# A change to a kernel

A Trainium2 kernel in raw Bass. Each change is traced through the code before it is run; then its result is given, and at the end why.

## The inputs

From the reference program:

~~~python
D_MODEL = 2048
BATCH = 1
SEQ = 256
DEPTH = 1
MLA_HEADS = 8
MLA_Q_RANK = 512
MLA_KV_RANK = 512
MLA_NOPE_DIM = 128
MLA_ROPE_DIM = 64
MLA_V_DIM = 128
MLA_WIDTH = MLA_HEADS * MLA_V_DIM
MLA_IN = MLA_Q_RANK + MLA_KV_RANK + MLA_ROPE_DIM
ROPE_THETA = 10000.0
Q_BLOCK = 128
RWKV_HEAD = 64
RWKV_HEADS = 16
RWKV_WIDTH = RWKV_HEADS * RWKV_HEAD
DECAY_RANK = 96
ICLR_RANK = 96
RWKV_SIZES = [RWKV_WIDTH, RWKV_WIDTH, RWKV_WIDTH, DECAY_RANK, DECAY_RANK, ICLR_RANK, ICLR_RANK]
RWKV_IN = sum(RWKV_SIZES)
GN_EPS = 64e-5
NORM_EPS = 1e-6
IN_SIZES = [MLA_IN, RWKV_IN, MLA_WIDTH, RWKV_WIDTH, D_MODEL, D_MODEL]
D_IN = sum(IN_SIZES)
_first_inputs = first_inputs
_narrow_inputs = first_inputs
PLE_DIM = 256
CONV_WIDTH = 31
HEAD_DIM = D_MODEL // 16
CONV_HEADS = 8
POOL_GROUPS = 4
FOURIER_HEADS = 4
CONV_DIM = CONV_HEADS * HEAD_DIM
POOL_DIM = POOL_GROUPS * HEAD_DIM
FOURIER_DIM = FOURIER_HEADS * HEAD_DIM
MIX_DIM = CONV_DIM + POOL_DIM + FOURIER_DIM
LN_EPS = 1e-5
def setup_inputs(seed=0):
    out = dict(first_inputs(seed))
    for name, value in second_inputs(seed + 1).items():
        if name != "x":
            out[name + "_2"] = value
    for name, value in third_inputs(seed + 2).items():
        if name != "x":
            out[name + "_3"] = value
    return out
def setup_inputs(seed=0):
    import zlib
    import numpy as np
    out = dict(_drawn_inputs(seed))
    spreads = {}
    factors = {}
    for name, (base, spread) in spreads.items():
        noise = np.random.default_rng([zlib.crc32(name.encode()), seed]).standard_normal(out[name].shape)
        drawn = base * np.exp(spread * noise) if base else spread * noise
        out[name] = __import__('jax').numpy.asarray(drawn.astype(out[name].dtype))
    for name, factor in factors.items():
        out[name] = (out[name] * factor).astype(out[name].dtype)
    return out
~~~

## The kernel

This version passes the check below. Parts that the changes do not touch are left out, as marked.

~~~python
from contextlib import ExitStack
import numpy as np
import concourse.bass as bass
from concourse import mybir
F32 = mybir.dt.float32
F32R = mybir.dt.float32r
I32 = mybir.dt.int32
ACT = mybir.ActivationFunctionType
ALU = mybir.AluOpType
AX = mybir.AxisListType
P = 128
T = 256
D = 2048
DC = D // P
COLS = 512
KPS = 4
SLOT = KPS * COLS
# ... lines 18 to 41 left out
STREAM = [
# ... lines 43 to 46 left out
    ("w_out2", 4, 4), ("ffn2", 4, 22), ("down2", 16, 4),
# ... lines 48 to 56 left out
def slot0(stage, j=0):
    return FIRST[stage][0] + FIRST[stage][1] * j
# ... lines 59 to 61 left out
ADA_RUNS = [16, 24, 32, 24]
# ... lines 63 to 65 left out
ADA_FIRST = [sum(ADA_RUNS[:k]) for k in range(len(ADA_RUNS))]
ADA_AT = []
# ... lines 68 to 73 left out
SPLIT = [("qa", "z"), ("br_rwkv", "w_out"), ("w_out2", "down3")]
# ... lines 75 to 103 left out
def offsets(items, at=0):
# ... lines 105 to 119 left out
    def give(self, ins, sem, by=1):
        self.n[sem.name] = self.n.get(sem.name, 0) + by
        ins.then_inc(sem, by)
    def wait(self, sem, more=0):
# ... lines 124 to 133 left out
GROUPS = [
# ... lines 135 to 137 left out
    ("conv_in", 4, (0, 1)), ("pool_in", 1, (0,)), ("four_in", 1, (1,)), ("w_out2", 4, (1, 0)),
    ("ffn2", 22, (0, 1)), ("ple_gate", 4, (0,)), ("down2", 4, (1,)),
# ... lines 140 to 157 left out
def build_program(nc, a):
# ... lines 159 to 162 left out
    def S(name):
        if name not in sems:
            sems[name] = ctx.enter_context(nc.semaphore(name))
        return sems[name]
    ring_at = -(-nc.sbuf_base // 32) * 32
    ring = sb("ring", [P, RING, SLOT])
    ring_parts = nc.alloc_sbuf_tensor_at("ring_parts", [P, RING, SLOT], F32R, offset=ring_at)
# ... lines 170 to 180 left out
    W = sb("work", [P, WORK])
    PS = ctx.enter_context(nc.psum_tensor("ps", [P, 8, 512], F32))
    def w(at, *shape):
        n = int(np.prod(shape))
        v = W[:, at:at + n]
        names = "abcde"[:len(shape)]
        if len(shape) == 1:
            return v
        return v.rearrange(f"p ({' '.join(names)}) -> p {' '.join(names)}", **{k: s for k, s in zip(names[1:], shape[1:])})
    def own(name, at, *shape, dt=F32R):
        return nc.alloc_sbuf_tensor_at(name, [P, *shape], dt, offset=work_at + 4 * at)[:]
    def con(name, n, at=0):
# ... lines 193 to 200 left out
    w_used = S("w_used")
    read_out = [S("read_out0"), S("read_out1")]
# ... lines 203 to 205 left out
    G = w(14336, 32, T)
# ... lines 207 to 220 left out
    HI_1, H1_HI = own("ring_hi1", 18432, 4, SLOT // 2), own("h1_hi", 22528, DC, T)
# ... lines 222 to 230 left out
    at = 22528
# ... lines 232 to 265 left out
    X_HI, X_LO = own("x_hi", 22528, DC, T), own("x_lo", 26624, DC, T)
    GU, GU2, GU3 = w(30720, 4, T), w(31744, 4, T), own("gu", 32768, 4, T, dt=F32)
    P2, P2_HI, P2_LO = w(33792, 2, T), own("p_hi", 34304, 2, T), own("p_lo", 33792, 2, T)
    BROW = w(20736, 2 * COLS)
    HI = own("ring_hi", 35504, 4, SLOT // 2)
    Q_SB, K_SB, V_SB = w(4096, 8, T), w(6144, 8, T), w(8192, 2, WIDTH)
    Q_DS, K_DS, K_IX = w(10240, 8, T), w(12288, T), w(12544, 2, T)
    V_DS, W_IX, Q_IX = w(13056, 2, P), w(13312, 2, IDX_HEADS), w(13376, 8, T)
    SBB = w(15424, 4, 4, TRI)
    ROT = CON[:, N_3:N_3 + 4 * T].rearrange("p (c t) -> p c t", t=T)
    TURN, TURNI, ANG = w(30720, 4, T), w(30720, 4, T).bitcast(I32), w(31744, 4, T)
    TURN_IX, TURN_DS = w(8192, 4, T), w(17472, 4, T)
    REL = w(25664, 4, TRI)
    LG, PTR = [w(25664, 4, TRI), w(21568, 4, TRI)], [w(27200, 4, TRI), w(23104, 4, TRI)]
    SCORE, LEFT, SBIAS = w(29760, TRI), w(30144, TRI), w(30528, TRI)
    TOP, SM3 = w(30912, 8), w(30920, 64)
    O3, O3_LO = w(31008, DC, T), own("o3_lo", 31008, DC, T)
    SQ3 = w(15424, DC, T)
    NORM3 = w(4096, DC, T)
    HS_HI = own("hs_hi", 21568, DC, T)
    HID3_HI, HID3_LO = own("hid3_hi", 4096, FF3_CHUNKS, T), own("hid3_lo", 15360, FF3_CHUNKS, T)
    H3_HI, H3_LO = own("h3_hi", 26624, DC, T), own("h3_lo", 0, DC, T)
    UP3 = w(30720, 8, T + 2)
    UC = own("uc", 32784, 8, T, dt=F32)
    GSIG = UP3[:, 0:4, 2:T + 2]
    SQF, OUT = w(0, DC, T), w(26624, DC, T)
# ... lines 292 to 298 stand in the diff
    @block.sync
    def _(sp):
        for k in range(4):
            sp.dma_start(X[:, 4 * k:4 * k + 4, :], a["x"][:, 4 * k:4 * k + 4, :]).then_inc(S(f"x_loaded{k}"), 16)
        for k in range(RING):
            sp.dma_start(ring[:, k, :], a["weights"][k]).then_inc(loaded[k], 16)
        with sp.Fori(0, (SLOTS - RING) // RING) as i:
            for k in range(RING):
                sp.wait_ge(w_used, i * RING + k + 1)
                sp.dma_start(ring[:, k, :],
                             a["weights"][bass.ds(i * RING + RING + k, 1), :, :].rearrange("a p n -> (a p) n"))\
                    .then_inc(loaded[k], 16)
        for n in range(SLOTS - SLOTS % RING, SLOTS):
            sp.wait_ge(w_used, n - RING + 1)
            sp.dma_start(ring[:, n % RING, :], a["weights"][n]).then_inc(loaded[n % RING], 16)
        for k in range(4):
            sp.wait_ge(S("out_ready"), k + 1)
            sp.dma_start(a["out"][:, 4 * k:4 * k + 4, :], OUT[:, 4 * k:4 * k + 4, :]).then_inc(S("out_stored"), 16)
        sp.wait_ge(S("out_stored"), 64)
    @block.tensor
    def _(pe):
        t = Tally(pe)
        mm = pe.matmul
        def weights(n, i=None, step=0):
            v = 16 * (n // RING + 1)
            pe.wait_ge(loaded[n % RING], v if i is None else v + i * (16 * step // RING))
            return ring[:, n % RING, :]
        def banks_free(name, j, i=None, step=0):
            p, n = PAIR[name, j]
            if n > 1:
                pe.wait_ge(read_out[p], n - 1 if i is None else n - 1 + i * step)
            return 2 * p
        def by_feature(n, per, rhs, b, i=None, step=0, k0=0, last=None, tiles=4, ready=None, base=0):
            last = k0 + per * KPS if last is None else last
            for s in range(per):
                ws = weights(n + s, i, step).rearrange("p (k c) -> p k c", k=KPS)
                ks = [k for k in range(KPS) if k0 + s * KPS + k < last]
                for k in ks:
                    kc = k0 + s * KPS + k
                    if ready is not None:
# ... lines 339 to 352 left out
        def by_parts(n, per, hi, lo, b, i=None, step=0, k0=0, last=None, ks=range(KPS), late=None, ready=None):
            last = k0 + per * len(ks) if last is None else last
            for s in range(per):
                e = SPLIT_AT[n + s]
                if late is not None and s == per - 1:
                    pe.wait_ge(S("hid_ready"), late)
                w_lo = ring_parts[:, (n + s) % RING, :].rearrange("p (k c) -> p k c", k=KPS)
                for half in range(2):
                    v = 2 * e + half + 1
                    pe.wait_ge(S("lo_ready"), v if i is None else v + i * 2 * step)
                    w_hi = high_ring(n + s)[:, 2 * (e % 2) + half, :].rearrange("p (k c) -> p k c", k=KPS // 2)
                    for k in range(KPS // 2):
# ... lines 365 to 369 left out
                        if ready is not None:
# ... lines 371 to 712 left out
        by_parts(slot0("w_out2"), 4, mix_hi, mix_lo, banks_free("w_out2", 0), ready=READY["mix"])
        pe.wait_ge(S("rooted"), t.value(S("sum_ready")))
        for j in range(1, 4):
            by_parts(slot0("w_out2", j), 4, mix_hi, mix_lo, banks_free("w_out2", j))
# ... lines 717 to 725 left out
        with pe.Fori(0, 11) as i:
            for j in range(2):
                by_parts(slot0("ffn2", j), 4, x_hi, x_lo, banks_free("ffn2", j, i, 1), i, 8, ready=READY["x1"] if j == 0 else None)
# ... lines 729 to 907 left out
    def _(act):
# ... lines 909 to 913 left out
        def group_done(name, j, i=None, step=0):
            n = used(name, j)
            act.wait_ge(w_used, n if i is None else n + i * step)
        def bank2(p):
            return PS[:, 2 * p:2 * p + 2, :].rearrange("p b n -> p (b n)")
        def split(first, count, i=None, step=0):
            for n in range(first, first + count):
                e = SPLIT_AT[n]
                r = 0 if i is None else i * step
                act.wait_ge(loaded[n % RING], 16 * (n // RING + 1) + (0 if i is None else i * (16 * step // RING)))
                for half in range(2):
                    if e >= 2:
                        if half == 0:
                            act.wait_ge(S("half_used"), e - 1 + r)
                        else:
                            act.wait_ge(w_used, SPLIT_SLOTS[e - 2] + 1 + r)
                    A(high_ring(n)[:, 2 * (e % 2) + half, :], ring[:, n % RING, half * (SLOT // 2):(half + 1) * (SLOT // 2)], ACT.Copy)\
                        .then_inc(S("hi_ready"), 1)
        def silu_row(run):
            act.wait_ge(S("c_loaded"), 16 * run + 16)
            A(ADA[run][2], ADA[run][1], ACT.Sigmoid).then_inc(S("sig_ready"), 1)
# ... lines 935 to 950 left out
        silu_row(0)
        split(a1 + 4, 1)
        for k, (nm, dst) in enumerate((("qa", QA), ("kva", KVA))):
            group_done(nm, 0)
            p, n = PAIR[nm, 0]
            A(dst.rearrange("p c t -> p (c t)"), bank2(p), ACT.Copy).then_inc(read_out[p], 1)
# ... lines 957 to 993 left out
        for j in range(2):
# ... lines 995 to 1001 left out
            A(SG1.rearrange("p c t -> p (c t)"), bank2(p), ACT.Sigmoid).then_inc(S("sig_ready"), 1)
            if j == 0:
                split(a1 + 43, 2)
        silu_row(1)
# ... lines 1006 to 1009 left out
        act.nop().then_inc(S("qraw_copied"), 1)
        for nm, dsts in (("q_nope", QN), ("k_nope", KN), ("v_mla", VM)):
            for j in range(2):
# ... lines 1013 to 1016 left out
                else:
                    A(dsts[:, 4 * j:4 * j + 4, :].rearrange("p c t -> p (c t)"), bank2(p), ACT.Copy)\
# ... lines 1019 to 1022 left out
        act.nop().then_inc(S("mla_ready"), 1)
        for hd in range(HEADS + 1):
# ... lines 1025 to 1032 left out
            if hd >= 1:
# ... lines 1034 to 1038 left out
                if g in (3, 7):
# ... lines 1040 to 1043 left out
                    A(SG1.rearrange("p c t -> p (c t)"), bank2(p), ACT.Sigmoid).then_inc(S("sig_ready"), 1)
# ... lines 1045 to 1049 left out
        with act.Fori(0, PAIRS) as i:
# ... lines 1051 to 1063 left out
            for d in range(2):
                A(SV[64:128, 4 * d:4 * d + 4, 0, 0:CH], tv[64:128, :, 0:CH], ACT.Copy)
                ins = A(SV[0:64, 4 * d:4 * d + 4, 1, CH:P], tv[0:64, :, CH:P], ACT.Copy)
            t.give(ins, S("vt_read"))
            t.wait(S("prep_cs"), 1)
            t.give(A(EP, CSUM, ACT.Exp, scale=-KAPPA), S("exps_ready"))
            t.give(A(EN, CSUM, ACT.Exp, scale=KAPPA), S("exps_ready"))
            t.give(A(EM, EM, ACT.Exp, scale=-KAPPA), S("exps_ready"))
            for d in range(2):
                t.wait(S("bkt_mm"), 1)
                for hh in range(2):
                    t.give(A(BKT[:, d, hh, :, :].rearrange("p a b -> p (a b)"), PS[:, 6 + hh, :], ACT.Copy), S("bkt_read"))
                t.wait(S("xy_mm"), 1)
                t.give(A(XY[:, d, 0, :, :].rearrange("p a b -> p (a b)"), PS[:, 5, :], ACT.Copy), S("x_init"))
            for l in range(2, 7):
                for d in range(2):
                    t.wait(S("xy_mm"), 1)
                    t.give(A(XY[:, d, 0].rearrange("p a b -> p (a b)"), PS[:, 3 + 3 * d, :], ACT.Copy), S("xy_ready"))
                if l < 6:
                    for d in range(2):
                        t.wait(S("yt_mm"), 1)
                        t.give(A(XY[:, d, 1].rearrange("p a b -> p (a b)"), PS[:, 4 + 3 * d, :], ACT.Copy), S("yt_ready"))
            t.wait(S("y_mm"), 1)
            act.wait_ge(S("const_loaded"), 32)
            t.give(A(RR_[:, bass.ds(i, 1), :].rearrange("p a t -> p (a t)"), PS[:, 2, 0:T], ACT.Copy), S("y_stored"))
            group_done("gates", 0, i, 4)
# ... lines 1090 to 1095 stand in the diff
        act.dma_start(X[:, :, :], a["x"]).then_inc(S("x_loaded0"), 16)
        act.wait_ge(S("gn_centred"), 1)
        A(w(31296, 2048), RR_.rearrange("p c t -> p (c t)"), ACT.Square).then_inc(S("gn_squared"), 1)
        act.wait_ge(S("gn_mm"), 2)
        A(w(33344, 2048), PS[:, 4:8, :].rearrange("p b n -> p (b n)"), ACT.Sqrt, bias=con("eps", 1, 1), scale=1.0 / CH)\
            .then_inc(S("gn_rooted"), 1)
        silu_row(2)
        sb_, so = slot0("br_rwkv"), slot0("w_out")
        split(sb_, 2)
        act.wait_ge(S("y_rwkv_ready"), 1)
        for k in range(2):
            A(ZR_HI[:, 4 * k:4 * k + 4, :], Z[:, 8 + 4 * k:12 + 4 * k, :], ACT.Copy).then_inc(S("hb_ready"), 1)
        for j in range(4):
            split(sb_ + 2 + 2 * j, 2)
            act.wait_ge(S("merged_ready"), j + 1)
            A(M1_HI[:, 4 * j:4 * j + 4, :], M1[:, 4 * j:4 * j + 4, :], ACT.Copy).then_inc(S("hb_ready"), 1)
        for j in range(4):
            split(so + 2 + 4 * j, 4 if j < 3 else 2)
            group_done("w_out", j)
            p, n = PAIR["w_out", j]
            t.give(A(SQ[:, 4 * j:4 * j + 4, :].rearrange("p c t -> p (c t)"), bank2(p), ACT.Square), S("squared"))
            A(O1[:, 4 * j:4 * j + 4, :].rearrange("p c t -> p (c t)"), bank2(p), ACT.Copy).then_inc(read_out[p], 1)
        root(4, 0, 1.0 / D, 0)
        def mean(bank, k, n):
            t.wait(S("sum_ready"), 1)
            t.give(A(STD[:, k, :], PS[:, bank, 0:T], ACT.Copy, scale=1.0 / n), S("rooted"))
# ... lines 1122 to 1135 left out
        for nm, dst in (("pool_in", PTM), ("four_in", FTM)):
            group_done(nm, 0)
            p, n = PAIR[nm, 0]
            A(dst.rearrange("p a b -> p (a b)"), bank2(p), ACT.Copy).then_inc(read_out[p], 1)
            act.wait_ge(read_out[p], n)
            act.nop().then_inc(S("ptm_copied"), 1)
# ... lines 1142 to 1145 left out
        A(PL.rearrange("p a b -> p (a b)"), bank2(2), ACT.Copy).then_inc(S("pooled_copied"), 1)
# ... lines 1147 to 1149 left out
        split(slot0("w_out2"), 1)
# ... lines 1151 to 1157 left out
        A(ZF.rearrange("p a b -> p (a b)"), bank2(2), ACT.Copy).then_inc(S("pooled_copied"), 1)
        split(slot0("w_out2") + 1, 1)
        mix_parts(12, 4, 2)
        split(slot0("w_out2") + 2, 1)
# ... lines 1162 to 1165 left out
        split(slot0("w_out2") + 3, 1)
        mix_parts(4, 4, 3)
        for j in range(4):
            split(slot0("w_out2") + 4 + 2 * j, 2)
            for k in range(4 * j, 4 * j + 4):
                A(X[:, k, :], X[:, k, :], ACT.Identity, bias=par("b_out", k), scale=ALPHA).then_inc(S("x_biased"), 1)
            if j == 1:
                silu_row(3)
# ... lines 1174 to 1176 left out
        split(slot0("w_out2") + 12, 6)
# ... lines 1178 to 1184 left out
        for k in range(DC):
            act.wait_ge(S("scaled"), k + 1)
            A(X_HI[:, k, :], PRE[:, k, :], ACT.Identity, bias=par("ln1_b", k))
            A(X[:, k, :], PRE[:, k, :], ACT.Identity, bias=par("ln1_b", k)).then_inc(S("x1_ready"), 1)
        with act.Fori(0, 11) as i:
            for j in range(2):
                split(slot0("ffn2", j) + 2, 4, i, 8)
                if j == 0:
                    group_done("ffn2", 0, i, 8)
                    A(GU.rearrange("p c t -> p (c t)"), bank2(0), ACT.Sigmoid).then_inc(S("ffn_sig"), 1)
        for j in range(4):
            split(slot0("down2", j) + 2, 4)
            act.wait_ge(w_used, slot0("down2", j) + 4)
            A(GU.rearrange("p c t -> p (c t)"), bank2(0), ACT.Sigmoid).then_inc(read_out[0], 1)
# ... lines 1199 to 1202 left out
        for k in range(DC):
            act.wait_ge(S("scaled"), DC + k + 1)
# ... lines 1205 to 1209 left out
        def modulated(n, shift, hi):
            for k in range(DC):
                act.wait_ge(S("scaled"), (2 + n) * DC + k + 1)
# ... lines 1213 to 1225 left out
        def copied(name, j, dst):
            group_done(name, j)
            p, _n = PAIR[name, j]
            A(dst.rearrange("p c t -> p (c t)"), bank2(p), ACT.Copy).then_inc(read_out[p], 1)
# ... lines 1230 to 1267 left out
        def sb_store(q):
            copied("v_q", 2 * q + 1, Q_DS[:, 4 * q:4 * q + 4, :])
            act.wait_ge(S("sb_mm"), 3 * q + 3)
            A(O3[:, 4 * q:4 * q + 4, :].rearrange("p c t -> p (c t)"), bank2(2), ACT.Copy).then_inc(S("sb_stored"), 1)
# ... lines 1272 to 1301 left out
        for q in range(2):
            act.wait_ge(S("ds_mm"), 5 + q)
            o = O3[:, 8 + 4 * q:12 + 4 * q, :]
            A(o.rearrange("p c t -> p (c t)"), bank2(2 - 2 * q), ACT.Copy).then_inc(S("ds_stored"), 1)
# ... lines 1306 to 1322 left out
        with act.Fori(0, 11) as i:
            for j in range(2):
                split(slot0("ffn3", j) + (2 if j == 0 else 3), 4 if j == 0 else 3, i, 8)
                group_done("ffn3", j, i, 8)
                act.wait_ge(S("hid3_full") if j == 0 else S("up_used"), i + 1)
                A(UP3[:, 4 * j:4 * j + 4, 2:T + 2], PS[:, 2 * j:2 * j + 2, :].rearrange("p b (c t) -> p (b c) t", t=T), ACT.Copy)\
                    .then_inc(read_out[j], 1)
                if j == 0:
                    split(slot0("ffn3") + 6, 1, i, 8)
                    act.wait_ge(S("gate_conv"), i + 1)
                    A(GSIG, UC[:, 0:4, :], ACT.Sigmoid).then_inc(S("ffn_sig"), 1)
        def final_gain(j):
            for k in range(4 * j, 4 * j + 4):
                ins = A(OUT[:, k, :], X[:, k, :], ACT.Copy, scale=par("fin_g", k))
            ins.then_inc(S("out_scaled"), 1)
        for j in range(4):
            split(slot0("down3", j) + 2, 11 if j < 3 else 9)
            act.wait_ge(S("x3_part"), 5 + j)
            t.give(A(SQF[:, 4 * j:4 * j + 4, :], X[:, 4 * j:4 * j + 4, :], ACT.Square), S("squared"))
            if j < 3:
                final_gain(j)
        root(4, 0, 1.0 / D, 0)
        final_gain(3)
    @block.gpsimd
    def _(gp):
        t = Tally(gp)
# ... lines 1349 to 1360 stand in the diff
        fetch_modulations(0)
        gp.wait_ge(S("stage_free"), 1)
        fetch_row(1)
        fetch_modulations(1)
        gp.wait_ge(S("q_rotated"), 1)
        gp.wait_ge(S("kk_summed"), 2)
        gp.memset(AK.rearrange("p a b -> p (a b)"), 0.0).then_inc(S("rw_zeroed"), 1)
        gp.wait_ge(S("ada_used"), ADA_FIRST[2])
        gp.memset(w(31296, 33024 - 31296), 0.0).then_inc(S("rw_zeroed"), 1)
        with gp.Fori(0, PAIRS) as i:
            gp.wait_ge(S("stage_free"), i + 1)
            gp.nop()
            for dst, src in ((RC, RR_), (KC, KK_), (NC_, NKK)):
                gp.tensor_copy(dst, src[:, bass.ds(i, 1), :].rearrange("p a t -> p (a t)"))
            gp.tensor_copy(PP, PR[:, bass.ds(PAR["pair"] + i * 8, 8)])
            gp.tensor_copy(VD, VV_[:, bass.ds(i, 1), :].rearrange("p a (c s) -> p (a c) s", s=CH).unsqueeze(2)
                           .broadcast_to([P, 4, 2, CH])).then_inc(S("staged"), 1)
            gp.wait_ge(S("const_loaded"), 32)
            gp.wait_ge(S("rb_ready"), i + 1)
            gp.tensor_copy(KK_[:, bass.ds(i, 1), :].rearrange("p a t -> p (a t)"), RB).then_inc(S("rb_stored"), 1)
            gp.wait_ge(S("rb_stored"), i + 1)
        gp.wait_ge(S("pair_done"), PAIRS + 1)
        gp.wait_ge(S("y_stored"), PAIRS)
        fetch_row(2)
# ... lines 1385 to 1392 stand in the diff
    @block.vector
    def _(v):
        t = Tally(v)
        tt, ts, stt = v.tensor_tensor, v.tensor_scalar, v.scalar_tensor_tensor
        def step(ins):
            t.give(ins, S("v_step"))
            v.wait_ge(S("v_step"), t.value(S("v_step")))
        def add_chunks(src, n, k):
            t.give(v.tensor_reduce(RED[:, k, :], src.rearrange("p c t -> p t c"), AX.X, ALU.add), S("red_ready"))
        def invert(k):
            t.wait(S("rooted"), 1)
            step(v.reciprocal(STD[:, k, :], STD[:, k, :]))
        def group_done(name, j, i=None, step_=0):
            n = used(name, j)
            v.wait_ge(w_used, n if i is None else n + i * step_)
        def bank2(p):
            return PS[:, 2 * p:2 * p + 2, :].rearrange("p b n -> p (b n)")
        def split(first, count, i=None, step_=0):
            for n in range(first, first + count):
                for half in range(2):
                    e = 2 * SPLIT_AT[n] + half
                    v.wait_ge(S("hi_ready"), e + 1 if i is None else e + 1 + i * 2 * step_)
                    x, lo = (r[:, n % RING, half * (SLOT // 2):(half + 1) * (SLOT // 2)] for r in (ring, ring_parts))
                    tt(lo, x, high_ring(n)[:, e % 4, :].bitcast(F32), ALU.subtract).then_inc(S("lo_ready"), 1)
        def silu_row(run):
            v.wait_ge(S("sig_ready"), (1, 4, 7, 16)[run])
            _slots, row, sig = ADA[run]
            step(tt(row, row, sig, ALU.mult))
        def modulation(first, count):
            for n in range(first, first + count):
                run, slot, loads = ADA_AT[n]
                x = ADA[run][0][slot]
                v.wait_ge(S(f"ada_loaded{slot}"), 16 * loads)
                v.tensor_tensor_reduce(x, x, ADA[run][1], 1.0, 0.0, ALU.mult, ALU.add, MOD[:, n:n + 1])\
                    .then_inc(S("ada_used"), 1)
# ... lines 1428 to 1444 left out
        silu_row(0)
        split(a1 + 4, 1)
        modulation(0, 1)
        split(a1 + 5, 1)
        modulation(1, 1)
        split(a1 + 6, 1)
        modulation(2, 1)
        split(a1 + 7, 1)
        modulation(3, 1)
# ... lines 1454 to 1457 left out
        modulation(4, 1)
# ... lines 1459 to 1461 left out
        modulation(5, 1)
        split(a1 + 11, 1)
        modulation(6, 1)
# ... lines 1465 to 1492 left out
        t.give(v.nop(), S("pad_free"), 2)
        for j in range(6):
# ... lines 1495 to 1500 left out
            t.give(v.nop(), S("pad_free"))
# ... lines 1502 to 1506 left out
            for k in range(4 if j < 5 else 1):
                if k > (1 if j == 3 else 0) or j == 5:
                    split(a1 + 18 + 4 * j + k, 1)
                if j < 3 and k < 3:
                    modulation(7 + 3 * j + k, 1)
        def gate_z(name, j, k):
            v.wait_ge(S("sig_ready"), 2 + k + (k >= 2))
            p, n = PAIR[name, j]
            tt(Z[:, 4 * k:4 * k + 4, :].rearrange("p c t -> p (c t)"), bank2(p), SG1.rearrange("p c t -> p (c t)"),
               ALU.mult).then_inc(read_out[p], 1)
            v.wait_ge(read_out[p], n)
            t.give(v.nop(), S("z_gated"))
# ... lines 1519 to 1544 left out
        t.give(v.nop(), S("stage_free"))
# ... lines 1546 to 1556 left out
        silu_row(1)
        modulation(16, 6)
        scale = float(NOPE + ROPE) ** -0.5
        for hd in range(HEADS + 2):
# ... lines 1561 to 1582 left out
            if hd < HEADS:
                modulation(22 + 2 * hd + (hd > 0) + (hd > 4), (3, 2, 2, 2, 3, 2, 2, 2)[hd])
        t.give(v.nop(), S("pair_done"))
# ... lines 1586 to 1595 left out
        with v.Fori(0, PAIRS) as i:
# ... lines 1597 to 1624 left out
            t.give(v.nop(), S("stage_free"))
# ... lines 1626 to 1645 left out
            for k in range(4):
# ... lines 1647 to 1654 left out
                if k == 3:
                    v.wait_ge(S("sa_ready"), t.value(S("sa_ready")))
                    t.give(v.nop(), S("pair_done"))
# ... lines 1658 to 1674 left out
        stt(yf, sums, -1.0 / CH, yf, ALU.mult, ALU.add).then_inc(S("gn_centred"), 1)
        def first_branch(j):
            group_done("br_mla", j)
            p, n = PAIR["br_mla", j]
            tt(M1[:, 4 * j:4 * j + 4, :].rearrange("p c t -> p (c t)"), bank2(p),
               G[:, 4 * j:4 * j + 4, :].rearrange("p c t -> p (c t)"), ALU.mult).then_inc(read_out[p], 1)
        first_branch(0)
        v.wait_ge(S("gn_rooted"), 1)
        v.wait_ge(S("gn_centred"), 1)
        sd = w(33344, 2048)
        step(v.reciprocal(sd, sd))
        first_branch(1)
        step(tt(yf, yf, sd, ALU.mult))
        for k in range(8):
            ins = ts(RR_[:, k, :], RR_[:, k, :], par("gn_g", k), par("gn_b", k), ALU.mult, ALU.add)
        step(ins)
        v.wait_ge(S("gn_mm"), 3)
        step(tt(sd, sums, vf, ALU.mult))
        step(tt(yf, yf, sd, ALU.add))
        zr = Z[:, 8:16, :].rearrange("p c t -> p (c t)")
        tt(zr, zr, yf, ALU.mult).then_inc(S("y_rwkv_ready"), 1)
        silu_row(2)
        sb_, so = slot0("br_rwkv"), slot0("w_out")
        split(sb_, 2)
        for k in range(2):
# ... lines 1700 to 1708 stand in the diff
            group_done("br_rwkv", j)
            p, n = PAIR["br_rwkv", j]
            sh = SHB[:, j % 2].rearrange("p c t -> p (c t)")
            tt(sh, bank2(p), G[:, 16 + 4 * j:20 + 4 * j, :].rearrange("p c t -> p (c t)"), ALU.mult).then_inc(read_out[p], 1)
            v.wait_ge(read_out[p], n)
            m = M1[:, 4 * j:4 * j + 4, :]
            mf = m.rearrange("p c t -> p (c t)")
            t.give(tt(mf, mf, sh, ALU.add), S("merged_ready"))
# ... lines 1717 to 1728 stand in the diff
        t.wait(S("squared"), 1)
        invert(0)
        v.wait_ge(S("x_loaded0"), 32)
        for j in range(2):
            v.wait_ge(read_out[j], PAIR["w_out", 2 + j][1])
        for k in range(DC):
            step(stt(O1[:, k, :], O1[:, k, :], par("g_post", k), STD[:, 0, :], ALU.mult, ALU.mult))
            t.give(tt(X[:, k, :], X[:, k, :], O1[:, k, :], ALU.add), S("x_ready"))
        def centre(src, n, k):
            add_chunks(src, n, k)
            t.wait(S("rooted"), 1)
# ... lines 1740 to 1746 stand in the diff
            for m in range(4):
                ins = stt(UPAD[:, 4 * j + m, 15:15 + T], PS[:, 2 + m // 2, (m % 2) * T:(m % 2 + 1) * T],
                          par("b_in", 4 * j + m), SGB[:, m, :], ALU.add, ALU.mult)
            ins.then_inc(read_out[1], 1)
            v.wait_ge(read_out[1], PAIR["conv_in", 2 * j + 1][1])
            t.give(v.nop(), S("conv_u_ready"))
            for c in range(4 * j, 4 * j + 4):
                t.give(ts(ACC[:, c, :], UPAD[:, c, 0:T], par("taps", c), par("b_dw", c), ALU.mult, ALU.add), S("conv_step"))
            with v.Fori(0, TAPS - 1) as i:
                for m in range(4):
                    c = 4 * j + m
                    v.wait_ge(S("conv_step"), i * 4 + (4 * TAPS * j + m + 1))
                    stt(ACC[:, c, :], W[:, bass.ds(i + (c * (T + TAPS - 1) + 1), T)],
                        PR[:, bass.ds(i * 8 + (PAR["taps"] + 8 + c), 1)],
                        ACC[:, c, :], ALU.mult, ALU.add).then_inc(S("conv_step"), 1)
            t.n["conv_step"] = 4 * TAPS * (j + 1)
            v.wait_ge(S("conv_step"), 4 * TAPS * (j + 1))
        centre(ACC, 8, 0)
        t.wait(S("squared"), 1)
        add_chunks(SQ2[:, 0:8, :], 8, 1)
        v.wait_ge(S("pool_mm"), 1)
        for g in range(4):
            ins = ts(MIX[:, 8 + g, :], PS[:, 6 + g // 2, (g % 2) * T:(g % 2 + 1) * T], par("b_pool", g), par("s_pool", g),
                     ALU.add, ALU.mult)
        t.give(ins, S("mix_ready"))
        split(slot0("w_out2"), 1)
# ... lines 1773 to 1779 left out
        split(slot0("w_out2") + 1, 1)
# ... lines 1781 to 1784 left out
        split(slot0("w_out2") + 2, 1)
        for k in range(8):
            v.wait_ge(S("sig_ready"), 8 + k)
            t.give(stt(MIX[:, k, :], SQ2[:, k, :], par("cln_b", k), SQ2[:, 8 + k, :], ALU.add, ALU.mult), S("mix_ready"))
            if k == 6:
                split(slot0("w_out2") + 3, 1)
# ... lines 1791 to 1794 left out
        flat = lambda x: x.rearrange("p c t -> p (c t)")
# ... lines 1796 to 1804 left out
                step(ins)
                step(ts(TURN, TURN, MAGIC, None, ALU.add))
                step(ts(TURN, TURN, MAGIC, None, ALU.subtract))
            elif part == 1:
                for c in TWO_PI:
                    step(stt(ANG, TURN, -c, ANG, ALU.mult, ALU.add))
                for k in (0, 2):
                    ins = ts(ANG[:, k, :], ANG[:, k, :], float(np.pi / 2), None, ALU.add)
                step(ins)
                t.give(ts(ANG, ANG, PI_BELOW, -PI_BELOW, ALU.min, ALU.max), S("angles_ready"))
            else:
                v.wait_ge(S("rot_ready"), 1)
                for k in (1, 3):
                    ins = ts(ROT[:, k, :], ROT[:, k, :], con("freq", 1, k), None, ALU.mult)
                step(ins)
        split(slot0("w_out2") + 4, 2)
        for j in range(4):
            group_done("w_out2", j)
            p, n = PAIR["w_out2", j]
            v.wait_ge(S("x_biased"), 4 * j + 4)
            tt(flat(PRE[:, 4 * j:4 * j + 4, :]), flat(X[:, 4 * j:4 * j + 4, :]), bank2(p), ALU.add).then_inc(read_out[p], 1)
            if j == 0:
                split(slot0("w_out2") + 6, 2)
                angles(0)
                split(slot0("w_out2") + 8, 2)
# ... lines 1830 to 1836 stand in the diff
                    v.wait_ge(read_out[PAIR["w_out2", q][0]], PAIR["w_out2", q][1])
# ... lines 1838 to 1844 stand in the diff
        t.give(v.nop(), S("summands"))
        def layer_norm(g, pre, low=False):
            t.wait(S("rooted"), 1)
            for j in range(4):
                o = pre[:, 4 * j:4 * j + 4, :]
                t.give(tt(o, o, rows(STD[:, 0, :], 4), ALU.subtract), S("centred"))
            v.wait_ge(S("centred"), t.value(S("centred")))
            t.wait(S("squared"), 4)
            invert(1)
            for k in range(DC):
                t.give(stt(pre[:, k, :], pre[:, k, :], par(g, k), STD[:, 1, :], ALU.mult, ALU.mult), S("scaled"))
                if low and k >= 2:
                    parts_of(X_LO[:, k - 2, :], X, X_HI, k - 2, S("x1_ready"), k - 1)
        layer_norm("ln1_g", PRE, True)
        for k in range(DC - 2, DC):
            parts_of(X_LO[:, k, :], X, X_HI, k, S("x1_ready"), k + 1)
        t.give(v.nop(), S("hid_ready"))
        def columns(i, first, count):
            for n in range(first, first + count):
                run, slot, loads = ADA_AT[ADA_FIRST[3] + n]
                x = ADA[3][0][slot]
                v.wait_ge(S(f"ada_loaded{slot}"), 16 * loads + i * (16 * FFN2_COLUMNS // ADA_RINGS[3]))
                v.tensor_tensor_reduce(x, x, ADA[3][1], 1.0, 0.0, ALU.mult, ALU.add, MOD4[:, n:n + 1]).then_inc(S("ada_used"), 1)
# ... lines 1868 to 1884 stand in the diff
                v.wait_ge(read_out[1], i + PAIR["ffn2", 2 * at + 1][1])
                hh, hl = (x[:, bass.ds(i * 4 + 4 * at, 4), :].rearrange("p c t -> p (c t)") for x in (HID_HI, HID_LO))
# ... lines 1887 to 1893 stand in the diff
        ffn2(6, 0, True)
        ffn2(5, 6, False)
        t.give(tt(MOD[:, :], MOD[:, :], par("b_ada", 0, 96), ALU.add), S("mod_ready"))
        t.give(v.nop(), S("ple_read"))
        for j in range(4):
            x = X[:, 4 * j:4 * j + 4, :]
            split(slot0("down2", j) + 2, 5)
            v.wait_ge(w_used, slot0("down2", j) + 5)
            v.wait_ge(read_out[0], PAIR["ple_gate", j][1])
            t.give(tt(flat(GU2), bank2(2), flat(GU), ALU.mult), S("ple_read"))
            v.wait_ge(S("ple_read"), j + 2)
            step(stt(x, x, ALPHA, GU2, ALU.mult, ALU.add))
            split(slot0("down2", j) + 7, 11 if j < 3 else 10)
            v.wait_ge(w_used, slot0("down2", j) + 16)
            tt(flat(x), flat(x), bank2(1), ALU.add).then_inc(read_out[1], 1)
            v.wait_ge(read_out[1], PAIR["down2", j][1])
            if j == 2:
                add_chunks(X[:, 0:12, :], 12, 0)
        t.give(v.nop(), S("summands"))
        layer_norm("ln2_g", X[:, :, :])
        v.wait_ge(S("params_loaded"), 80)
        v.wait_ge(S("mod_ready"), 1)
        for gain, at_ in (("n1_g", 16), ("n2_g", 64)):
            ins = stt(MOD[:, at_:at_ + DC], MOD[:, at_:at_ + DC], 1.0, par(gain, 0, DC), ALU.add, ALU.mult)
        step(ins)
        def scaled_norm(n, at_, hi):
            invert(0)
            for k in range(DC + 2):
                if k < DC:
                    t.give(stt(NORM3[:, k, :], X[:, k, :], MOD[:, at_ + k:at_ + k + 1], STD[:, 0, :], ALU.mult, ALU.mult),
                           S("scaled"))
# ... lines 1925 to 1947 left out
        t.give(v.nop(), S("turn_read"))
        def rotate_queries(x, j, bank, k, turned, nth):
# ... lines 1950 to 1952 left out
            t.give(v.nop(), S("turn_read"))
        def score(q):
# ... lines 1955 to 1960 left out
            t.give(v.nop(), S("rel_used"))
# ... lines 1962 to 1970 left out
        def sb_softplus(q, between=None):
            v.wait_ge(S("sb_copied"), 2 * q + 2)
            step(stt(sp, z, 0.0, e, ALU.max, ALU.add))
            if between is not None:
# ... lines 1975 to 2051 left out
        def gated_residual(name, j, gate):
# ... lines 2053 to 2060 left out
            t.give(v.nop(), S("x3_part"))
# ... lines 2062 to 2071 left out
        t.give(v.nop(), S("x3_ready"))
# ... lines 2073 to 2092 left out
        def gated_up(k):
            v.wait_ge(S("ffn_sig"), k + 12)
# ... lines 2095 to 2098 left out
            step(v.tensor_copy(hh, flat(UC[:, 4:8, :])))
            t.give(tt(hl, flat(UC[:, 4:8, :]), hh.bitcast(F32), ALU.subtract), S("hid_ready"))
            v.wait_ge(S("hid_ready"), t.value(S("hid_ready")))
        t.give(v.nop(), S("hid3_full"))
        t.give(v.nop(), S("up_used"))
# ... lines 2104 to 2134 left out
def packed(x, width=COLS):
    K, N = x.shape
    kps = SLOT // width
# ... lines 2138 to 2140 left out
    return out.reshape(n, kps, P, width).transpose(0, 2, 1, 3).reshape(n, P, SLOT)
def columns(x, chunks=None):
    x = np.asarray(x).reshape(-1, P).T
    if chunks is not None and x.shape[1] < chunks:
        x = np.concatenate([x, np.zeros((P, chunks - x.shape[1]), x.dtype)], 1)
    return x
# ... lines 2147 to 2153 left out
def weight_slots(g):
# ... lines 2155 to 2191 left out
    groups("w_out2", np.concatenate([g["w_out_2"][0][1024:], g["w_out_2"][0][:1024]], 0))
    for j in range(11):
        groups("ffn2", g["w_gate_2"][0][:, 512 * j:512 * j + 512])
        groups("ffn2", g["w_up_2"][0][:, 512 * j:512 * j + 512])
# ... lines 2196 to 2221 left out
def params(g):
# ... lines 2223 to 2225 left out
    for k, name in enumerate(("rwkv_w0_f", "rwkv_w0_b", "rwkv_a0_f", "rwkv_a0_b", "rwkv_k_a", "rwkv_r_k")):
        pair[:, :, k] = columns(g[name].reshape(-1))
    mu = g["rwkv_mu"]
    part = {
        "g_pre": columns(g["g_pre"]), "q_norm": columns(g["mla_q_norm"]), "kv_norm": columns(g["mla_kv_norm"]),
        "mu_lora": columns(padded_rank(mu[None, o:])), "mu_rkv": columns(mu[:o]), "pair": pair.reshape(P, -1),
        "k_k": columns(g["rwkv_k_k"]), "gn_g": columns(g["rwkv_gn_g"]), "gn_b": columns(g["rwkv_gn_b"]),
        "g_post": columns(g["g_post"]),
    }
    g2 = {n[:-2]: x[0] for n, x in g.items() if n.endswith("_2")}
    part.update({
        "b_in": columns(g2["b_in"]), "taps": g2["w_dw"].reshape(TAPS, 8, P).transpose(2, 0, 1).reshape(P, -1),
        "b_dw": columns(g2["b_dw"]), "cln_g": columns(g2["conv_ln_g"]), "cln_b": columns(g2["conv_ln_b"]),
        "b_pool": columns(g2["b_pool"]), "s_pool": columns(g2["pool_scale"]), "b_four": columns(g2["b_fourier"]),
        "b_out": columns(g2["b_out"]), "ln1_g": columns(g2["ln1_g"]), "ln1_b": columns(g2["ln1_b"]),
        "ln2_g": columns(g2["ln2_g"]), "ln2_b": columns(g2["ln2_b"]),
        "b_ada": columns(g["b_ada_3"][0]),
    })
    two = lambda x: np.concatenate([columns(x[:FF3], FF3_CHUNKS), columns(x[FF3:], FF3_CHUNKS)], 1)
    part.update({
        "n1_g": columns(g["norm1_g_3"]), "sb_g": columns(g["sb_norm_g_3"]), "ds_g": columns(g["dsa_norm_g_3"]),
        "n2_g": columns(g["norm2_g_3"]), "fin_g": columns(g["final_norm_g_3"]), "conv_b": two(g["conv_b_3"][0]),
# ... lines 2248 to 2309 left out
    for hh in (0, 64):
        f64[hh:hh + 16] = np.tile(np.power(f32(500000.0), -np.arange(8, dtype=f32) / f32(8)), 2)
    sign = lambda x, n: np.where((x > 0) & (r % (64 if n == 8 else 128) < n), -1.0, 1.0)
    three["freq"] = np.stack([f128, sign(f128, 16), f64, sign(f64, 8), r * 0, r * 0, r * 0, r * 0], 1)
    three["e0"] = np.zeros((P, P))
    c3 = np.concatenate([np.asarray(three[n], f) for n, _ in C_3], 1)
    return c1, c3
def lora2(g):
    out = np.zeros((PAIRS + 1, P, 4, P), np.float32)
    for k, name in enumerate(("rwkv_w2_f", "rwkv_w2_b", "rwkv_a2_f", "rwkv_a2_b")):
        out[:PAIRS, :LORA, k, :] = g[name].reshape(LORA, PAIRS, P).transpose(1, 0, 2)
    return out.reshape(PAIRS + 1, P, 4 * P)
def kernel(**inputs):
    import concourse.bacc as _bacc
    from concourse.bass_utils import run_bass_kernel_spmd as _run
    g = {name: np.asarray(x) for name, x in inputs.items()}
    c1, c3 = constants()
    p1, p2, p3 = params(g)
    arrays = {
        "x": fm(g["x"][0]), "weights": weight_slots(g), "ada": ada_slots(g), "const1": c1, "const3": c3, "params1": p1, "params2": p2,
        "params3": p3, "lora2": lora2(g), "p": fm(g["p_2"][0, 0]), "b_rows": g["b_in_2"][:, 2 * WIDTH:],
        "positions": g["positions_3"].reshape(1, T), "c_row": g["c_3"].reshape(1, D),
    }
    nc = _bacc.Bacc("TRN2", target_bir_lowering=False, num_devices=1, dynamic_dma_scratch_size=1024)
    feeds, a = {}, {}
    for name, x in arrays.items():
# ... lines 2336 to 2341 stand in the diff
    return r.results[0]["out"].transpose(2, 1, 0).reshape(1, T, D)
~~~

## The check

Each version is built for the chip and then run in the instruction-level simulator with its race detector on. The run must end, and the outputs must be finite and agree with the reference within bounds. A version can fail by a data race, a semaphore race, a deadlock, NaN or inf, wrong values, a read of memory that it has not written, or a refusal by the build. The simulator fills memory that was never written with NaN and refuses most reads of bytes that still belong to an earlier tile. The race detector takes semaphore waits and drains, with what follows from them, as order. Queue order serves between TensorE's matmuls and transposes, except in the row-tile case below; on another engine it does not order a compute instruction's write after an earlier compute instruction's read, whatever the distance. It also counts as data races, when nothing orders them, two engines on one PSUM bank and 32-partition quadrant, reads included; two matmuls from different row tiles of one tiling mode into one bank and quadrant; and two Pool instructions in which different Q7 cores both read or both write the same 16 partitions, the cores being counted from each operand's start partition. A wait on an engine's compute instruction covers its earlier compute instructions. Most reads of SBUF or PSUM bytes last written under another tensor's name are refused, padding included.

## Change 1, to the kernel above

~~~diff
--- before.py
+++ after.py
@@ -292,7 +292,7 @@
     def in_slots(at, count):
         return [w(at + SLOT * k, SLOT) for k in range(count)]
     ADA = [(in_slots(8192, 2), w(33344, SLOT), w(37456, SLOT)), (in_slots(31296, 3), w(37440, SLOT), w(29184, SLOT)),
-           (in_slots(22528, 2), w(28672, SLOT), w(31296, SLOT)), (in_slots(6144, 2), w(17408, SLOT), w(19456, SLOT))]
+           (in_slots(22528, 2), w(28672, SLOT), w(31296, SLOT)), ([w(19456, SLOT), w(8192, SLOT)], w(17408, SLOT), w(19456, SLOT))]
     def high_ring(n):
         return HI if n >= slot0("br_rwkv") else HI_1
     block = ctx.enter_context(nc.Block())
@@ -1090,6 +1090,11 @@
             A(G[:, bass.ds(i * 4, 4), :].rearrange("p c t -> p (c t)"), bank2(0), ACT.Sigmoid).then_inc(read_out[0], 1)
             t.leave(PAIRS)
         act.wait_ge(S("h_ready"), DC)
+        act.wait_ge(read_out[0], 8)
+        act.dma_start(a["gs"][0], G[:, 0:4, :].rearrange("p c t -> p (c t)")).then_inc(S("gs_done"), 16)
+        act.wait_ge(S("gs_done"), 16)
+        act.dma_start(G[:, 0:4, :].rearrange("p c t -> p (c t)"), a["gs"][0]).then_inc(S("gs_done"), 16)
+        act.wait_ge(S("gs_done"), 32)
         act.wait_ge(S("lw_loaded"), 16 * (PAIRS + 1))
         act.wait_ge(S("pair_done"), PAIRS + 1)
         act.wait_ge(S("y_stored"), PAIRS)
@@ -1349,12 +1354,14 @@
         gp.memset(PADS.rearrange("p a b c -> p (a b c)"), 0.0).then_inc(S("pads_zeroed"), 1)
         def fetch_row(run):
             gp.dma_start(ADA[run][1], a["c_row"].broadcast_to([P, D])).then_inc(S("c_loaded"), 16)
-        def fetch_modulations(run):
+        def fetch_modulations(run, second_free=None):
             slots = ADA[run][0]
             for n in range(ADA_FIRST[run], ADA_FIRST[run] + ADA_RUNS[run]):
                 if n - ADA_FIRST[run] >= ADA_RINGS[run]:
                     gp.wait_ge(S("ada_used"), n - ADA_RINGS[run] + 1)
                 slot = ADA_AT[n][1]
+                if second_free is not None and n == ADA_FIRST[run] + 1:
+                    gp.wait_ge(second_free, DC)
                 gp.dma_start(slots[slot], a["ada"][n]).then_inc(S(f"ada_loaded{slot}"), 16)
         gp.wait_ge(S("h_ready"), 1)
         fetch_row(0)
@@ -1385,8 +1392,8 @@
         fetch_modulations(2)
         gp.wait_ge(S("mix_ready"), 10)
         fetch_row(3)
-        gp.wait_ge(S("scaled"), DC)
-        fetch_modulations(3)
+        gp.wait_ge(S("row_ready"), 1)
+        fetch_modulations(3, S("scaled"))
         gp.wait_ge(S("ds_stored"), 2)
         gp.wait_ge(S("x3_ready"), 1)
         gp.memset(UP3.rearrange("p a b -> p (a b)"), 0.0).then_inc(S("up_zeroed"), 1)
@@ -1700,9 +1707,9 @@
             v.wait_ge(S("hb_ready"), k + 1)
             z = Z[:, 8 + 4 * k:12 + 4 * k, :]
             t.give(tt(ZR_LO[:, 4 * k:4 * k + 4, :], z, ZR_HI[:, 4 * k:4 * k + 4, :].bitcast(F32), ALU.subtract), S("parts_ready"), 4)
-        modulation(40, 3)
+        modulation(40, 1)
         first_branch(2)
-        modulation(43, 5)
+        modulation(41, 1)
         first_branch(3)
         for j in range(4):
             split(sb_ + 2 + 2 * j, 1)
@@ -1717,12 +1724,11 @@
             split(sb_ + 3 + 2 * j, 1)
             v.wait_ge(S("hb_ready"), 3 + j)
             t.give(tt(M1_LO[:, 4 * j:4 * j + 4, :], m, M1_HI[:, 4 * j:4 * j + 4, :].bitcast(F32), ALU.subtract), S("parts_ready"), 4)
-            if j in (1, 2):
-                modulation(47 + j, 1)
+            modulation(42 + j, 1)
         for n in range(14):
             split(so + 2 + n, 1)
-            if n < 12:
-                modulation(50 + n, 1)
+            if n < 13:
+                modulation(46 + n, 1)
             if n == 12:
                 t.wait(S("squared"), 3)
                 add_chunks(SQ[:, 0:12, :], 12, 0)
@@ -1740,7 +1746,7 @@
             t.give(tt(src, src, rows(STD[:, k, :], n), ALU.subtract), S("centred"))
         v.wait_ge(S("params_loaded"), 64)
         step(v.memset(UPAD.rearrange("p a b -> p (a b)"), 0.0))
-        modulation(62, 10)
+        modulation(59, 13)
         for j in range(2):
             group_done("conv_in", 2 * j + 1)
             v.wait_ge(read_out[0], PAIR["conv_in", 2 * j][1])
@@ -1830,7 +1836,10 @@
             if j == 1:
                 split(slot0("w_out2") + 10, 1)
                 angles(1)
-                split(slot0("w_out2") + 11, 3)
+                split(slot0("w_out2") + 11, 1)
+                silu_row(3)
+                t.give(v.nop(), S("row_ready"))
+                split(slot0("w_out2") + 12, 2)
             if j == 2:
                 split(slot0("w_out2") + 14, 1)
                 for q in (1, 2):
@@ -1838,7 +1847,6 @@
                 add_chunks(PRE[:, 0:12, :], 12, 0)
                 split(slot0("w_out2") + 15, 3)
                 angles(2)
-                silu_row(3)
                 v.wait_ge(S("p_hi"), 1)
                 tt(P2_LO, P2, P2_HI.bitcast(F32), ALU.subtract)
         v.wait_ge(read_out[0], PAIR["w_out2", 3][1])
@@ -1868,17 +1876,14 @@
         def ffn2(trips, at, with_columns):
             with v.Fori(0, trips) as i:
                 t.enter(i, {S("v_step"): 2 if with_columns else 1, S("hid_ready"): 1})
-                if with_columns:
-                    columns(i, 0, 1)
-                split(slot0("ffn2", 2 * at) + 2, 4, i, 8)
-                v.wait_ge(S("ffn_sig"), i + (at + 1))
-                tt(flat(GU2), bank2(0), flat(GU), ALU.mult).then_inc(read_out[0], 1)
-                if with_columns:
-                    columns(i, 1, 1)
-                split(slot0("ffn2", 2 * at + 1) + 2, 2, i, 8)
-                if with_columns:
-                    columns(i, 2, 1)
-                split(slot0("ffn2", 2 * at + 1) + 4, 2, i, 8)
+                for j in range(2):
+                    for n in range(4):
+                        split(slot0("ffn2", 2 * at + j) + 2 + n, 1, i, 8)
+                        if with_columns and n in (0, 2):
+                            columns(i, 2 * j + n // 2, 1)
+                    if j == 0:
+                        v.wait_ge(S("ffn_sig"), i + (at + 1))
+                        tt(flat(GU2), bank2(0), flat(GU), ALU.mult).then_inc(read_out[0], 1)
                 group_done("ffn2", 2 * at + 1, i, 8)
                 v.wait_ge(read_out[0], i + PAIR["ffn2", 2 * at][1])
                 tt(flat(GU3), bank2(1), flat(GU2), ALU.mult).then_inc(read_out[1], 1)
@@ -1887,7 +1892,6 @@
                 step(v.tensor_copy(hh, flat(GU3)))
                 t.give(tt(hl, flat(GU3), hh.bitcast(F32), ALU.subtract), S("hid_ready"))
                 if with_columns:
-                    columns(i, 3, 1)
                     v.wait_ge(S("ada_used"), i * FFN2_COLUMNS + (ADA_FIRST[3] + FFN2_COLUMNS))
                     step(v.tensor_copy(MOD[:, bass.ds(i * FFN2_COLUMNS + ADA_FIRST[3], FFN2_COLUMNS)], MOD4))
                 t.leave(trips)
@@ -2336,6 +2340,7 @@
         x = np.ascontiguousarray(x)
         feeds[f"in_{name}"] = x
         a[name] = nc.dram_tensor(f"in_{name}", x.shape, mybir.dt.from_np(x.dtype), kind="ExternalInput").ap()
+    a["gs"] = nc.dram_tensor("gate_store", (8, P, 4 * T), F32, kind="Internal").ap()
     a["out"] = nc.dram_tensor("out", (P, DC, T), F32, kind="ExternalOutput").ap()
     build_program(nc, a)
     r = _run(nc, [feeds], core_ids=[0])
~~~

### Trace

**Step 1. The diff in order.**
- `ADA[3]`: the two column slots move from work 6144..8192 and 8192..10240 to 19456..21504 and 8192..10240. The row stays at 17408 and the sigmoid at 19456, so slot 0 now overlays the sigmoid.
- ScalarE, after the pair loop: it waits `read_out[0]` at 8, stores G[:, 0:4] to DRAM `gs[0]`, waits, loads it back and waits. New semaphore `gs_done`.
- Pool: `fetch_modulations` gains `second_free`. Run 3 starts on `row_ready`, and its second load waits for `scaled` at 16.
- VectorE: run-2 modulations are redistributed in five places.
- VectorE: `silu_row(3)` moves from j == 2 to j == 1, and `row_ready` is added.
- `ffn2`: splits and columns are interleaved.
- Host: Internal DRAM tensor `gate_store` [8, 128, 1024].

**Step 2. Are the run-2 columns still each used once, in order?** `ADA_FIRST` is 0, 16, 40, 72. The new calls give 40, then 41, then `42 + j` = 42..45, then `46 + n` for n = 0..12 = 46..58, then `modulation(59, 13)` = 59..71. None is missing or repeated. The last call stands where it stood, before the conv loop, so the slots and row of run 2 are held no longer than before. Pool waits only for `ada_used` between its loads. The changed schedule closes on the count.

**Step 3. Can slot 0 be loaded over the sigmoid?** ScalarE writes 19456..21504 in `silu_row(3)` and raises `sig_ready`. VectorE waits for 16 of it, multiplies inside `step`, and `step` waits for `v_step`. Only then comes `t.give(v.nop(), S("row_ready"))`. The Trainium skill's PSUM page warns that an increment on a nop does not show that earlier engine work completed, but here the `v_step` wait has already shown it. Pool waits `row_ready` at 1 before load 72. The overlay is ordered.

**Step 4. Does moving `silu_row(3)` make a cycle?** VectorE reaches it after splits up to `w_out2` + 11. ScalarE does its `silu_row(3)` at its j == 1, before it splits slots 8 to 11, which VectorE has already awaited. `c_loaded` = 64 comes from `fetch_row(3)`, gated on `mix_ready` 10, and the mix is complete before these output groups. No cycle.

**Step 5. Is 19456..21504 free until the columns end?** The sigmoid had already overwritten it at ScalarE's j == 1, so nothing live from before can be there. The hidden buffers' declarations are left out. Each `ffn2` trip writes four chunks, 1024 floats per part, so six trips fill 6144 floats. The old slots began at exactly 6144, and the row at 17408 = 11264 + 6144. That fits HID_HI at 0 and HID_LO at 11264, with 44 chunks each. On that layout slot 0 is first written by the hidden parts in trip 8, and 8192 in HID_HI also in trip 8. Columns end in trip 5, whose last lines wait for `ada_used` at 5·4 + 76 = 96. Where the first layer norm puts its squares is left out, so that part cannot be checked. Slot 1 keeps its old gate, `scaled` at 16.

**Step 6. Column loads and the new `ffn2` loop.** Load 72 goes to slot 0, 73 to slot 1 after `scaled`, and 74 waits for `ada_used` 73. In trip i the columns are `2 * j + n // 2` = 0, 1, 2, 3, at j, n = (0,0), (0,2), (1,0), (1,2). Splits cover +2..+5 for j = 0 and again for j = 1, as before. Trip 0 handles 72..75, trip 3 handles 84..87, trip 5 handles 92..95. The tally stays at two `v_step` per trip, since `columns` uses none. The `MOD4` copy still waits for all four columns, and its `step` precedes the next trip's writes. Pool waits for nothing later in VectorE's trip. This closes.

**Step 7. The gate store's read.** G is work 14336 onward, so G[:, 0:4] is 14336..15360. It is written by ScalarE's sigmoid at i = 0. Both sides of the DMA are [128, 1024] fp32, which is legal from ScalarE's queue. Does `act.wait_ge(read_out[0], 8)` prove the sigmoid landed? Earlier groups also raise `read_out[0]`, so 8 may be met before the gates start. The order comes from elsewhere: if PE uses `banks_free` for the gates with i, as its definition provides, trip 1 waits for the sigmoid of trip 0, and ScalarE waits for trip 1 by `group_done`. Later loop waits such as `y_mm` also follow from ScalarE results of later trips. The store's read is ordered. The load-back waits for `gs_done` 16, which settles the write after the read and the DRAM read after the write.

**Step 8. The load-back and its reader.** The load writes G[:, 0:4] again, and ScalarE alone waits for `gs_done` 32. The reader is VectorE's `first_branch(0)`, which multiplies bank2(p) by `G[:, 0:4, :]`. Its printed wait is `group_done("br_mla", 0)`, on `w_used` from PE. Which chain could carry `gs_done` 32 to VectorE? After the load ScalarE raises, in order, `x_loaded0` (by a DMA) and then `gn_squared`. VectorE waits `x_loaded0` at 32 only much later, before the X update. `gn_squared` itself needs `gn_centred`, given just before `first_branch(0)`. The wait for `gn_rooted`, which would carry the order, stands after `first_branch(0)`.

**Step 9. Can PE carry it?** `br_mla` is not in a `SPLIT` range (`br_rwkv` to `w_out` starts later), so its weights need no ScalarE copy. Its bank wait concerns reads made no later than the gate trips, before the load-back. A `gn_squared` wait by PE ahead of `br_mla` 0 would help. PE's lines are left out. VectorE's order (centre, branch 0, wait for root, reciprocal, branch 1) has branch 0 fill the time while squares and root are made, which points to PE running `br_mla` 0 before the second group-norm sum. In that order nothing links the load to the read. The Trainium skill's DMA page says only the full completion count shows the data landed, and VectorE would hold no such count.

**Step 10. The rest of that hunk.** The later waits for `pair_done` and `y_stored` and the reload of X follow unchanged. The delay on ScalarE makes no cycle, because the DMAs wait on nothing downstream. The DRAM tensor is written before it is read.

**Step 11. Weighing.** The modulation, slot and `ffn2` changes hold as far as the lines show. The weak place is the rewrite of G[:, 0:4] after its consumers' old order was already established: the load is awaited by ScalarE only, and `first_branch(0)` comes before VectorE's first visible wait on later ScalarE work. The values are identical before and after, so wrong numbers would not show it, but the detector would report an unordered DMA write and VectorE read. The remaining doubt is PE's unseen order of `br_mla` 0 against `gn_mm` 2. The forecast is a data race.

Verdict before the run: it fails with a data race (chance of passing: 32 in 100).

### Result

The version failed with a data race.

~~~text
RaceCondition: Single-core race (core 0)
READ(work) without proper synchronization with prior op WRITE(work) that updates gs_done to 32, but this READ only waited on gs_done >= 0. The prior op is SDMA packets on HWDGE queue of Activation (qActDynamicHW) engines 0,1,2,3,4,5,6,7,8,9,10,11,12,13,14,15 (#13 on engine 0).
Prior Instruction I-15845 : ACT DMACopy wait:S[gs_done]>=16 out=[dt.float32@work_set+14336:[[39600, 128], [1, 1024]]] in=[dt.float32@gate_store_set:[[1024, 128], [1, 1024]]] queue=qActDynamicHW mode=Copy oob_is_err=True cce_op=AluOpType.bypass single_packet=False ant_dge_precooked=True  update:S[gs_done]+=16
Current Instruction I-18736 : DVE TensorTensor wait:S[w_used]>=94 out=[dt.float32@work_set:[[39600, 128], [1, 1024]]] in=[dt.float32@ps_set:[[4096, 128], [1, 1024]], dt.float32@work_set+14336:[[39600, 128], [1, 1024]]] op=AluOpType.mult  update:S[read_out0]++1
~~~

## Trying a fix

Steps 8 and 9 found this fault: I-15845 is ScalarE's load into G at work 14336, and I-18736 is `first_branch(0)` on VectorE, which holds `w_used` 94 but `gs_done` 0. VectorE must wait for `gs_done` 32 before that first printed read.

~~~diff
--- before.py
+++ after.py
@@ -1686,4 +1686,5 @@
             tt(M1[:, 4 * j:4 * j + 4, :].rearrange("p c t -> p (c t)"), bank2(p),
                G[:, 4 * j:4 * j + 4, :].rearrange("p c t -> p (c t)"), ALU.mult).then_inc(read_out[p], 1)
+        v.wait_ge(S("gs_done"), 32)
         first_branch(0)
         v.wait_ge(S("gn_rooted"), 1)
~~~

The total of `gs_done` is 16 + 16, so 32 proves that the store and the load-back have both landed before G[:, 0:4] is read. VectorE raises `gn_centred` before the new wait, and ScalarE issues both DMAs before it waits for `gn_centred`, so no cycle appears. No count changes. The remaining risk is a hidden second fault, chiefly the early load into 19456..21504 beside left-out first-layer-norm buffers. A pass is likely. Chance of passing: 82 in 100.

The patched version passed the check.

The run confirms the order and, as a whole, the kept slots and interleaved columns; no hunk was tested alone, and the patched version was not run on a chip. It cures the fault. It gives up any overlap of the load-back with `first_branch(0)`. "VectorE must wait for `gs_done` 32" is too strict: a semaphore ScalarE raised after its own wait would also carry the order. No other place needs mending.

## Why change 1 failed

The deciding rule is the check's: semaphore waits and drains, with what follows from them, are the order. The Trainium skill's DMA page agrees that the full completion count is what shows landed data. Before the change the sigmoid was the only printed producer of these gates, so no DMA write stood between it and the read.

On a chip the load likely rewrites the values already there, since the store was waited for and no printed line alters these gates in between. Early or late, the read should get the same numbers, so this looks like the checker's objection only. This is not run.

The trace in hindsight. The forecast was right, by the real cause. Steps 8 and 9 decided it, and both hold on that point.

Step 9 guessed TensorE's order from VectorE's. The message settles that no order from the load reached the read. Step 7 rested on `banks_free` being used for the gates; the patched version keeps the store and passed, so the check accepts that the store's read follows the sigmoid. Step 5 rested on an unseen hidden-buffer layout and on unseen squares. Its arithmetic holds (19456 − 11264 = 8192, trip 8), and the patched version keeps the new slots, the `row_ready` gate and the interleaved columns, so those doubts close for the check. No second fault showed.

To carry over. When a change rewrites a live buffer by DMA on one engine's queue, find each later reader or writer of those bytes, on any engine, and name what puts it after the DMA's completion: a wait that carries the DMA's full count to it, or what else follows from semaphore waits and drains. A wait that the reader executes after the read does not count, even when the bytes written back are the same.
